# A change to a kernel

A Trainium2 kernel in raw Bass. Each change is traced through the code before it is run; then its result is given, and at the end why.

## The inputs

From the reference program:

~~~python
D_MODEL = 1024
BATCH = 1
SEQ = 512
DEPTH = 2
CONF_WIDTH = 512
CONF_KERNEL = 31
SC_WIDTH = 512
SC_KERNEL = 3
MLA_HEADS = 8
QK_NOPE = 64
QK_ROPE = 32
V_HEAD = 64
Q_LORA = 384
KV_LORA = 256
MLA_WIDTH = MLA_HEADS * V_HEAD
ROPE_THETA = 10000.0
Q_BLOCK = 128
N_BRANCH = 3
LN_EPS = 1e-5
RMS_EPS = 1e-6
DEEPNORM_ALPHA = (2 * DEPTH) ** 0.25
DEEPNORM_BETA = (8 * DEPTH) ** -0.25
ADA_SCALE = 0.5
IN_SIZES = (2 * CONF_WIDTH, CONF_WIDTH, 3 * SC_WIDTH, SC_WIDTH, Q_LORA, KV_LORA, QK_ROPE, MLA_WIDTH, N_BRANCH * D_MODEL)
D_IN = 2 * CONF_WIDTH + CONF_WIDTH + 3 * SC_WIDTH + SC_WIDTH + Q_LORA + KV_LORA + QK_ROPE + MLA_WIDTH + N_BRANCH * D_MODEL
CTX_LEN = 256
GRID_W = 64
N_MIXERS = 2
EXPAND = 2
D_INNER = EXPAND * D_MODEL
MLSTM_HEADS = 4
MLSTM_HEAD_DIM = D_INNER // MLSTM_HEADS
CHUNK = 64
CONV_K = 3
FOURIER_GROUPS = 8
FOURIER_GROUP_DIM = D_INNER // FOURIER_GROUPS
N_MLSTM_LAYERS = (DEPTH + 1) // 2
N_FOURIER_LAYERS = DEPTH // 2
EPS = 1e-6
H = MLSTM_HEADS
def setup_inputs(seed=0):
    out = dict(first_inputs(seed))
    for name, value in second_inputs(seed + 1).items():
        if name != "x":
            out[name + "_2"] = value
    return out
def setup_inputs(seed=0):
    import zlib
    import numpy as np
    out = dict(_drawn_inputs(seed))
    spreads = {}
    factors = {'b_ada': 8.0,
     'conv_a_w': 2.808,
     'conv_a_b': 8.0,
     'ln_a_g': 8.0,
     'ln_a_b': 8.0,
     'q_norm_g': 8.0,
     'kv_norm_g': 8.0,
     'w_uq': 8.0,
     'w_ukv': 4.372,
     'w_c_out': 4.558,
     'm_conv_b_2': 3.446,
     'm_b_i_2': 8.0}
    for name, (base, spread) in spreads.items():
        noise = np.random.default_rng([zlib.crc32(name.encode()), seed]).standard_normal(out[name].shape)
        drawn = base * np.exp(spread * noise) if base else spread * noise
        out[name] = __import__('jax').numpy.asarray(drawn.astype(out[name].dtype))
    for name, factor in factors.items():
        out[name] = (out[name] * factor).astype(out[name].dtype)
    return out
~~~

## The kernel

This version passes the check below. Parts that the changes do not touch are left out, as marked.

~~~python
from contextlib import ExitStack
import numpy as np
import concourse.bass as bass
from concourse import mybir
F32 = mybir.dt.float32
F32R = mybir.dt.float32r
I32 = mybir.dt.int32
ACT = mybir.ActivationFunctionType
ALU = mybir.AluOpType
AX = mybir.AxisListType.X
D = 1024
KT = D // 128
S = 512
# ... lines 14 to 22 left out
SM_SCALE = (NOPE + ROPE) ** -0.5
CTX = 256
SEQ = CTX + S
# ... lines 26 to 28 left out
MH = 4
DH = E2 // MH
NC = DH // 128
# ... lines 32 to 36 left out
POOL_PIECE = 256
# ... lines 38 to 66 left out
class Count:
# ... lines 68 to 75 left out
    def also(self, *label):
        assert label not in self.at, label
        self.at[label] = self.n
    def when(self, *label):
        return self.known[label] if self.known is not None else 1
def program(nc, io, known):
    ctx = ExitStack()
    with ctx:
# ... lines 84 to 93 left out
        R_T, R_Q, R_V, R_C = 138 * KB, 148 * KB, 180 * KB, 196 * KB
        T = 2 * KB
# ... lines 96 to 135 left out
        ident, mask, ones = (at(R_C + T + 512 * i, [128, 128]) for i in range(3))
# ... lines 137 to 144 left out
        eps_ln, eps_rms = at(o_small, [128, 1]), at(o_small + 32, [128, 1])
        scale1 = at(o_small + 64, [128, 2, KT])
        mx, nb, ri = (at(o_small + 128 + 32 * i, [128, 2]) for i in range(3))
        rs, eps_x, spare = at(o_small + 224, [128, 4]), at(o_small + 256, [128, 1]), at(o_small + 288, [128, 1])
# ... lines 149 to 156 left out
        banks = [ctx.enter_context(nc.psum_tensor(f"bank{i}", [128, 512], F32)) for i in range(8)]
        x_park = nc.dram_tensor("x_park", [KT, 128, S], F32, kind="Internal").ap()
        pe_done, act_done, dve_done = sem("pe_done"), sem("act_done"), sem("dve_done")
# ... lines 160 to 162 left out
        shift_landed, scale_landed = ([[sem(f"{n}_landed{g}{half}") for half in range(2)] for g in range(4)] for n in ("shift", "scale"))
        own_landed, first_vec_landed = sem("own_landed"), sem("first_vec_landed")
        ada_sums, ada_taken = sem("ada_sums"), sem("ada_taken")
        c_landed, vec_landed, ident_landed, causal_landed, pos_landed = (sem(f"{n}_landed") for n in ("c", "vec", "ident", "causal", "pos"))
# ... lines 167 to 186 left out
        g_F = [at((100 + 3 * i) * KB, [128, SEQ]) for i in range(2)]
        g_M = [at((106 + 3 * i) * KB, [128, SEQ]) for i in range(2)]
# ... lines 189 to 193 left out
        y_b = at(132 * KB, [128, NC, S])
# ... lines 195 to 198 left out
        g_G = at(o_acc, [128, SEQ])
        s_f = at(o_acc, [128, SEQ])
        h_c = at(164 * KB, [128, 4, DH])
        yH, yL = at(172 * KB, [128, NC, S], F32R), at(180 * KB, [128, NC, S], F32R)
        t2 = [at((188 + 2 * i) * KB, [128, S]) for i in range(4)]
        mask_b = at(R_C, [128, 128])
        m_cols = at(R_C + 512, [128, 4, 4, 8])
# ... lines 206 to 226 left out
        xc_park = nc.dram_tensor("xc_park", [MH, NC, 128, S], F32, kind="Internal").ap()
# ... lines 228 to 231 left out
        xm_back, xc_back, s_back = sem("xm_back"), sem("xc_back"), sem("s_back")
# ... lines 233 to 250 left out
        AB = {key: BASE_A + i for i, key in enumerate(A_ORDER)}
# ... lines 252 to 267 left out
        def Z_BANK(h): return 1 if h else 0
# ... lines 269 to 272 left out
        cp, ca, cd = (Count(known and known[i]) for i in range(3))
        p, a, d = cp.mark, ca.mark, cd.mark
        P, A, Dn = cp.when, ca.when, cd.when
# ... lines 276 to 302 left out
        ADA_AT = [[46 + 32 * m // len(part) for m in range(len(part))] for part in ADA_PRODUCTS]
# ... lines 304 to 306 left out
        ADA_DONE = [[max(m for m, t in enumerate(tiles) if t == k) for k in range(len(order))] for tiles, order in zip(ADA_TILE, ADA_ORDER)]
# ... lines 308 to 311 left out
        def _(sp):
# ... lines 313 to 371 left out
            for n, source in enumerate(A_SOURCE):
# ... lines 373 to 379 left out
        def _(pool):
            def low_part(b, slot):
                pool.wait_ge(weights_hi, b + 1)
                for i in range(0, BLK, POOL_PIECE):
                    part = slice(i, i + POOL_PIECE)
                    low = pool.tensor_tensor(w_lo[slot][:, part], w_raw[slot][:, part], w_hi[slot][:, part].bitcast(F32), ALU.subtract)
                low.then_inc(weights_lo, 1)
            def key_value_low(b):
                pool.wait_ge(weights_hi, b + 1)
                for n in range(4):
                    t, i = n // 2, 4 * (n % 2)
                    part = slice(POOL_PIECE * n, POOL_PIECE * (n + 1))
                    low, high = (w[b % RING][:, part].rearrange("p (h c) -> p h c", h=4) for w in (w_lo, w_hi))
                    low = pool.tensor_tensor(low, by_head(w_raw[b % RING])[:, i:i + 4, t, :], high.bitcast(F32), ALU.subtract)
                low.then_inc(weights_lo, 1)
            def key_rope_low(b):
                pool.wait_ge(weights_hi, b + 1)
                high, raw = (w[:].rearrange("p (t c) -> p t c", c=128) for w in (hi_of(b), raw_of(b)))
                for t in (0, KT // 2):
                    tiles = slice(t, t + KT // 2)
                    low = pool.tensor_tensor(high[:, tiles, 0:64], raw[:, tiles, 64:128], high[:, tiles, 64:128].bitcast(F32), ALU.subtract)
                low.then_inc(weights_lo, 1)
            for b in range(B_UKV(0)):
# ... lines 403 to 406 left out
                for i in range(0, BLK, POOL_PIECE):
                    part = slice(i, i + POOL_PIECE)
                    low = pool.tensor_tensor(lo_of(b)[:, part], raw_of(b)[:, part], hi_of(b)[:, part].bitcast(F32), ALU.subtract)
# ... lines 410 to 428 left out
            for b in range(BASE_A, BASE_B):
                low_part(b, b % RING)
                for h in range(MH):
                    for c in range(NC):
                        if (h or c < 3) and b == ((AB["x", h, 3],) * 2 + (AB["q", h, 0], AB["q", h, 1]) if h else (AB["x", 1, 0], AB["gates", 1], AB["x", 1, 2], AB["q", 0, 1]))[c]:
                            pool.wait_ge(act_done, A("xcH", h, c))
                            for i in range(0, SEQ, POOL_PIECE):
                                part = slice(i, i + POOL_PIECE)
                                low = pool.tensor_tensor(xcL[:, c, part], c_acc[c % 2][:, part], xcH[:, c, part].bitcast(F32), ALU.subtract)
# ... lines 438 to 442 left out
        def _(act):
# ... lines 444 to 466 left out
            def first_u(j):
# ... lines 468 to 470 left out
                act.activation(uH[:, j, :], x[:, j, :], ACT.Identity, bias=ada[:, 0, j:j + 1], scale=scale1[:, 0, j:j + 1])\
                    .then_inc(act_done, a(0, "uH", j))
            act.dma_start(vec[:, 0:FIRST_VEC], io["vectors"][:, 0:FIRST_VEC]).then_inc(first_vec_landed, 16)
            act.dma_start(ident[:], io["ident"]).then_inc(ident_landed, 16)
# ... lines 475 to 477 left out
            act.activation(c_t[:], c_in[:], ACT.Tanh, scale=0.5).then_inc(act_done, a("c_tanh"))
# ... lines 479 to 484 left out
            def root_ahead():
                act.activation(spare[:], eps_rms[:], ACT.Sqrt).then_inc(act_done, a())
# ... lines 487 to 494 left out
            def norm_squares(tiles, js, cols, label, tmp=tmp, ready=None):
                for j in js:
# ... lines 497 to 501 left out
                    act.activation(tmp[j % n][:, 0:cols], tiles[:, j, :], ACT.Square).then_inc(act_done, a(*label, "sq", j))
# ... lines 503 to 508 left out
            def norm_std(cols, n, label, tmp=tmp, bank=3):
                act.wait_ge(pe_done, P(*label, "sq", n - 1))
                if cols == S:
                    cols = S // 4
                act.activation(tmp[2][:, 0:cols], banks[bank][:, 0:cols], ACT.Sqrt, bias=eps_rms[:], scale=1.0 / (128 * n))\
                    .then_inc(act_done, a(*label, "std"))
            def norm_high(hi, j, cols, shift, label, tmp=tmp):
                act.wait_ge(dve_done, Dn(*label, "scaled", j))
                act.activation(hi[:, j, :], tmp[3 + j % 2][:, 0:cols], ACT.Identity, bias=shift).then_inc(act_done, a(*label, "uH", j))
            def x_source(l, i): return io["x"][i] if l == 0 else x_park[i]
            for l in range(L1):
# ... lines 520 to 554 left out
                act.activation(tmp[2][:, 0:128], banks[2][:, 0:128], ACT.Sqrt, bias=eps_rms[:], scale=1.0 / QL).then_inc(act_done, a(l, "q_std"))
# ... lines 556 to 565 left out
                act.activation(tmp[0][:], banks[2][:], ACT.Sqrt, bias=eps_rms[:], scale=1.0 / KVL).then_inc(act_done, a(l, "kv_std"))
# ... lines 567 to 587 left out
                def exp_unit():
# ... lines 589 to 597 left out
                    act.activation(prob[:, u % 2, 0:n], banks[3 + u % 2][:, 0:n], ACT.Exp, bias=nb[:, u % 2:u % 2 + 1],
                                   scale=SM_SCALE, accum_out=rs[:, u % 4:u % 4 + 1]).then_inc(act_done, a(l, "exp", u))
                def scale_unit(u):
                    n = (UNITS[u][0] + 1) * 128
                    act.wait_ge(dve_done, Dn(l, "rsum", u))
                    act.activation(prob[:, u % 2, 0:n], prob[:, u % 2, 0:n], ACT.Copy, scale=ri[:, u % 2:u % 2 + 1]).then_inc(act_done, a(l, "scaled", u))
# ... lines 604 to 609 left out
                def first_tap(j):
                    act.wait_ge(dve_done, Dn(l, "a", j))
                    act.activation(a_acc[:, j, :], a_pad[:, j, 0:S], ACT.Identity, bias=V("conv_a_b", l, j), scale=V("conv_a_w", l, j * TAPS_A))\
# ... lines 613 to 634 left out
                for j in range(NA):
                    def mid(j=j):
# ... lines 637 to 639 left out
                        act.activation(tmp[j % 2][:], banks[0][:], ACT.Tanh, scale=0.5).then_inc(act_done, a(l, "a2", j))
# ... lines 641 to 647 left out
                for j in range(NA):
                    for k, name in enumerate(("xb", "gc", "gb", "bg")):
                        def mid(j=j, k=k, name=name):
# ... lines 651 to 655 left out
                            if name == "bg":
# ... lines 657 to 660 left out
                                act.activation(tmp[0][:], banks[k % 2][:], ACT.Tanh, scale=0.5).then_inc(act_done, a(l, "bg", j))
# ... lines 662 to 665 left out
                for j in range(NA):
                    def mid(j=j):
# ... lines 668 to 672 left out
                        act.activation(tmp[0][:], banks[j % 2][:], ACT.Tanh, scale=0.5).then_inc(act_done, a(l, "ag", j))
                        split_to(B_AG(l) + j + 1 + RING)
                    units(24 + j, mid)
                for j in range(NA):
                    def mid(j=j):
                        act.wait_ge(pe_done, P(l, "cg", j))
                        act.wait_ge(dve_done, Dn(l, "csilu", j - 1) if j else Dn(l, "ag", NA - 1))
                        act.activation(tmp[0][:], banks[j % 2][:], ACT.Tanh, scale=0.5).then_inc(act_done, a(l, "cg", j))
# ... lines 681 to 685 left out
                def c_high(j):
# ... lines 687 to 689 left out
                    act.activation(cH[:, j, :], c_silu[:, j, :], ACT.Copy, scale=0.5).then_inc(act_done, a(l, "cH", j))
                def merge_gate(j, k):
# ... lines 692 to 697 left out
                    act.activation(sig[3 * c + k][:], banks[(3 * c + k) % 2][:], ACT.Tanh, scale=0.5)\
# ... lines 699 to 706 left out
                act.activation(tmp[2][:, 0:128], banks[3][:, 0:128], ACT.Sqrt, bias=eps_ln[:], scale=1.0 / WA).then_inc(act_done, a(l, "a_std"))
# ... lines 708 to 711 left out
                for j in range(NA):
# ... lines 713 to 715 left out
                    act.activation(a_acc[:, j, :], a_acc[:, j, :], ACT.Identity, bias=V("ln_a_b", l, j), scale=V("ln_a_g", l, j))\
                        .then_inc(act_done, a(l, "a_affine", j))
                    act.wait_ge(act_done, A(l, "a_affine", j))
                    act.activation(tmp[j % 2][:], a_acc[:, j, :], ACT.Tanh, scale=0.5).then_inc(act_done, a(l, "a_tanh", j))
                merge_gate(0, 2)
                for j in range(NA):
                    act.wait_ge(dve_done, Dn(l, "a_out", j))
                    act.activation(aH[:, j, :], a_acc[:, j, :], ACT.Copy, scale=0.25).then_inc(act_done, a(l, "aH", j))
# ... lines 724 to 729 left out
                for q in range(4):
# ... lines 731 to 736 left out
                    for n in range(6):
                        act.wait_ge(pe_done, P(l, "yb", 2 * q + n // 3, n % 3))
                        split_to(B_Y(l) + 9 * q + 6 + (n + 1) // 2 + RING)
                        if n >= 4:
# ... lines 741 to 743 left out
                            act.activation(mH[:, j, :], sig[3 * c][:], ACT.Copy, scale=0.5).then_inc(act_done, a(l, "mH", j))
# ... lines 745 to 775 left out
                act.activation(tmp[2][:, 0:128], banks[3 + l][:, 0:128], ACT.Sqrt, bias=eps_x[:], scale=1.0 / D).then_inc(act_done, a(l, "x_std"))
# ... lines 777 to 810 left out
            def first_taps(c):
# ... lines 812 to 816 left out
                act.activation(acc[:, 0:CTX], line_pad[c % 2][:, 0:CTX], ACT.Identity, bias=V("m_conv_b", 0, c), scale=w(3)).then_inc(act_done, a())
                act.activation(acc[:, CTX:].rearrange("p (r w) -> p r w", w=GW), grid_pad[c % 2][:, 0:GR, 0:GW], ACT.Identity,
                               bias=V("m_conv_b", 0, c), scale=w(0)).then_inc(act_done, a("first_taps", c))
# ... lines 820 to 822 left out
            def xc_high(h, c):
                act.wait_ge(dve_done, Dn("xc", h, c))
                act.dma_start(xc_park[h, c], c_acc[c % 2][:, CTX:]).then_inc(xc_parked[c % 2], 16)
# ... lines 826 to 828 left out
            def last_input():
# ... lines 830 to 844 left out
                act.dma_start(xc_park[0, 3], c_acc[1][:, CTX:]).then_inc(xc_parked[1], 16)
# ... lines 846 to 854 left out
            act.activation(spare[:], eps_rms[:], ACT.Tanh).then_inc(act_done, a())
# ... lines 856 to 882 left out
            for h in range(MH):
# ... lines 884 to 918 left out
                for e in range(NC):
                    act.wait_ge(pe_done, P("k", h, e))
                    latents, context = KEY_BANK[e % 2]
                    act.activation(kH[:, e, CTX:], banks[latents][:], ACT.Copy, scale=DH ** -0.5).then_inc(act_done, a("kH", h, e))
                    act.activation(kH[:, e, 0:CTX], banks[context][:, 0:CTX], ACT.Copy, scale=DH ** -0.5).then_inc(act_done, a("kcH", h, e))
# ... lines 924 to 946 left out
                        xc_tanh(1, 2)
                        pads(1, 3)
                    xc_high(h + 1, 2)
                    score_out(h, 2)
                    score_out(h, 3)
                    continue
                for i in range(4):
                    if i == 3:
                        act.wait_ge(dve_done, Dn("g_G_row", 1))
                        act.activation(g_G[32:40, :], g_Mb[0:8, :], ACT.Copy).then_inc(act_done, a("g_G_low"))
                    score_out(h, i)
                    if i == 0:
                        act.wait_ge(dve_done, Dn("g_abs"))
# ... lines 960 to 981 stand in the diff
                    act.wait_ge(act_done, A("g_row", h, 1))
                    for k in range(2):
                        bias = m_cols[:, i, k, 4 * k + h:4 * k + h + 1]
                        act.activation(w_dir[:, k, d0:d1], w_dir[:, k, d0:d1], ACT.Exp, bias=bias).then_inc(act_done, a())
                        spans = [(0, d0)] if k == 0 else [(0, CTX), (d1, SEQ)]
                        for lo, hi in spans:
                            if lo < hi:
                                act.activation(w_dir[:, k, lo:hi], g_row[:, k, lo:hi], ACT.Exp, bias=bias).then_inc(act_done, a())
                    ca.also("w_dir", h, i)
                def values(tiles):
                    for t in tiles:
                        act.wait_ge(pe_done, P("v_t", h, t))
                        if h and t == 0:
                            act.wait_ge(pe_done, P("pv", h - 1, 3))
                        act.activation(vH[:, t, :], banks[V_BANK[t]][:], ACT.Copy).then_inc(act_done, a("vH", h, t))
                def o_tanh(i):
                    act.wait_ge(pe_done, P("o", h, i))
                    act.wait_ge(dve_done, Dn("ya", *divmod(NC * h + i - 1, NC)) if h or i else Dn("m_cols"))
                    act.activation(t2[0][:], banks[O_BANK(h)][:], ACT.Tanh, scale=0.5).then_inc(act_done, a("o", h, i))
                    split_to(B_Z(h) + 2 * i + 1 + RING)
                def z_tanh(i):
                    act.wait_ge(pe_done, P("z", h, i))
                    act.activation(t2[1][:], banks[Z_BANK(h)][:], ACT.Tanh, scale=0.5).then_inc(act_done, a("z", h, i))
                    split_to(B_Z(h) + 2 * i + 2 + RING)
                def turned(i):
                    act.wait_ge(pe_done, P("p_t", h, i))
                    if h or i:
                        act.wait_ge(pe_done, P("pv", *divmod(4 * h + i - 1, 4)))
                    act.activation(ptH[:, 0:CTX], banks[2][:, 0:CTX], ACT.Copy).then_inc(act_done, a())
                    act.activation(ptH[:, CTX:], banks[3][:], ACT.Copy).then_inc(act_done, a("ptH", h, i))
                def y_high(c):
                    act.wait_ge(dve_done, Dn("y", h, c))
                    if h:
                        act.wait_ge(pe_done, P("out", h - 1, KT - 1))
# ... lines 1016 to 1021 stand in the diff
                z_tanh(0)
                if h == 0:
                    values((4, 5))
                turned(0)
                weights_dir(1)
                o_tanh(1)
                turned(1)
                weights_dir(2)
                z_tanh(1)
                turned(2)
                weights_dir(3)
                o_tanh(2)
                turned(3)
                z_tanh(2)
                act.wait_ge(dve_done, Dn("h_c", h, 3))
                act.activation(h_sd[:], h_mv[:, :, 1], ACT.Sqrt, bias=eps_rms[:]).then_inc(act_done, a("h_std", h))
# ... lines 1038 to 1052 left out
                for j in range(KT):
                    if j == 6 and h + 1 < MH:
                        g_rows_out(h + 1)
# ... lines 1056 to 1079 left out
            def fz_evac(g):
# ... lines 1081 to 1083 left out
                act.activation(f_b[:], banks[5][:, 0:HP], ACT.Copy, scale=V("not_first")).then_inc(act_done, a("f_b", g))
                if g + 1 == FG:
                    half_out()
                for c in range(2):
# ... lines 1088 to 1092 left out
                    act.activation(f_s[c][:], banks[c][:], ACT.Tanh, scale=0.5).then_inc(act_done, a("fz", g, c))
                    split_to(B_FZ(g) + c + 1 + RING)
            def fy_high(g):
                for c in range(2):
# ... lines 1097 to 1100 left out
                    act.activation(fyH[:, 2 * g + c, :], f_s[c][:], ACT.Copy, scale=0.5).then_inc(act_done, a("fyH", g, c))
            def half_out():
                act.wait_ge(dve_done, Dn("half_y"))
                act.activation(half_yH[:], half_t[:], ACT.Copy, scale=0.5).then_inc(act_done, a("half_yH"))
# ... lines 1105 to 1134 left out
        def _(dve):
            def wd(*label):
                dve.wait_ge(dve_done, Dn(*label) if label else cd.n)
            def wa(*label):
                dve.wait_ge(act_done, A(*label))
# ... lines 1140 to 1145 left out
            def low_of(scale, dst, src, hi, *label):
                dve.scalar_tensor_tensor(dst, src, scale, hi.bitcast(F32), ALU.mult, ALU.subtract).then_inc(dve_done, d(*label))
# ... lines 1148 to 1150 left out
            dve.memset(eps_rms[:], RMS_EPS).then_inc(dve_done, d("consts"))
# ... lines 1152 to 1162 left out
            def ada_folded(row, bias, first, n, slot):
                for m in range(4):
                    part, at = slice(32 * m, 32 * (m + 1)), 16 * slot
                    dve.tensor_tensor(ada[part, row, first:first + n], banks[7][part, at + m:at + 4 * n:4],
                                      V("b_ada", bias, first, n)[part, :], ALU.add).then_inc(dve_done, d())
            def fold_table():
                dve.tensor_tensor(fold[:, 0:32], ident[:, 0:32], ident[:, 32:64], ALU.add).then_inc(dve_done, d())
                for m in (2, 3):
                    wd()
                    dve.tensor_tensor(fold[:, 0:32], fold[:, 0:32], ident[:, 32 * m:32 * (m + 1)], ALU.add).then_inc(dve_done, d())
# ... lines 1173 to 1175 left out
            def products(block):
                l, at = divmod(block, PER_LAYER)
                before = len(ADA_PRODUCTS[0]) * l
                while made[0] < before + len(ADA_PRODUCTS[l]) and ADA_AT[l][made[0] - before] <= at:
# ... lines 1180 to 1191 left out
                    if tile == KT - 1:
                        ada_quarter(acc, slot)
                        if m == len(ADA_PRODUCTS[l]) - 1:
                            cd.also("ada_quarters", l)
# ... lines 1196 to 1221 left out
            def first_out(g):
# ... lines 1223 to 1225 left out
                shift, scale = (banks[7][:, at:at + 64:32] for at in (128, 192))
                dve.tensor_tensor(ada[:, 0, 2 * g:2 * g + 2], shift, V("b_ada", 0, 2 * g, 2), ALU.add).then_inc(dve_done, d())
                dve.tensor_tensor(scale1[:, 0, 2 * g:2 * g + 2], scale, scale1[:, 1, 2 * g:2 * g + 2], ALU.add).then_inc(dve_done, d("first_out", g))
# ... lines 1229 to 1253 left out
            def norm_recip(cols, label, tmp=tmp):
                wa(*label, "std")
                if cols == S:
# ... lines 1257 to 1259 left out
                dve.reciprocal(tmp[2][:, 0:cols], tmp[2][:, 0:cols]).then_inc(dve_done, d())
                wd()
            def norm_parts(tiles, hi, lo, js, cols, shift, label, tmp=tmp, ready=None, rstd=None):
                def low_part(j):
                    wa(*label, "uH", j)
                    dve.scalar_tensor_tensor(lo[:, j, :], tmp[3 + j % 2][:, 0:cols], shift(j), hi[:, j, :].bitcast(F32),
                                             ALU.add, ALU.subtract).then_inc(dve_done, d(*label, "uL", j))
                for j in js:
# ... lines 1268 to 1271 left out
                    dve.scalar_tensor_tensor(tmp[3 + j % 2][:, 0:cols], tiles[:, j, :], scale1[:, 1, j:j + 1],
                                             rstd[:] if rstd else tmp[2][:, 0:cols], ALU.mult, ALU.mult).then_inc(dve_done, d(*label, "scaled", j))
# ... lines 1274 to 1297 left out
            def frames():
# ... lines 1299 to 1302 left out
                cd.also("frames")
            def spread_gates(h):
# ... lines 1305 to 1310 left out
                for n, v in enumerate(parts):
# ... lines 1312 to 1315 left out
                cd.also("gate_w", h)
            for l in range(L1):
# ... lines 1318 to 1351 left out
                def turned_keys(bank):
# ... lines 1353 to 1360 left out
                    for half in (slice(64, 96), slice(96, 128)):
                        dve.tensor_tensor(tmp[2][half, :], tmp[3][64:96, :], tmp[4][64:96, :], ALU.add).then_inc(dve_done, d())
                    cd.also(l, "k_rope")
# ... lines 1364 to 1442 left out
                for j in range(NA):
# ... lines 1444 to 1467 left out
                    def mid(j=j):
# ... lines 1469 to 1472 left out
                        cd.also(l, "bsilu", j)
# ... lines 1474 to 1579 left out
            def conv(h, c, first=0, last=12):
# ... lines 1581 to 1608 left out
                if last == len(order):
                    cd.also("conv", h, c)
# ... lines 1611 to 1624 left out
            for c in range(1, NC):
                conv(0, c, 0, 3)
                if c == 3:
                    cd.also("last_line")
# ... lines 1629 to 1638 left out
            for h in range(MH):
# ... lines 1640 to 1659 left out
                for e in range(NC):
                    latents, context = KEY_BANK[e % 2]
                    wa("kcH", h, e)
                    for k, (bank, lo, hi) in enumerate(((banks[latents], CTX, SEQ), (banks[context], 0, CTX))):
# ... lines 1664 to 1688 left out
                for lo, hi in ((0, CTX), (CTX, SEQ)):
                    v = tile[0:8, lo:hi]
                    yield v if k == 0 else v[:, ::-1]
            for k in range(2):
                for op, src, dst in ((ALU.add, g_lf, g_F[k]), (ALU.max, None, g_M[k])):
                    if op is ALU.max:
                        wd()
                        G = g_G if k == 0 else g_Mb
                        dve.tensor_tensor(G[0:8, :], g_in[0:8, :], g_F[k][0:8, :], ALU.subtract).then_inc(dve_done, d("g_G_row", k))
                        src = G
                        wd()
                    last = 0.0
                    for s_v, o_v, one in zip(spans(k, src), spans(k, dst), (g_one[0:8, 0:CTX], g_one[0:8, CTX:])):
# ... lines 1702 to 1714 stand in the diff
                    wa("g_row", h, 1)
                for k, m in enumerate((mask, mask_b)):
                    dve.tensor_tensor(w_dir[:, k, d0:d0 + 128], g_row[:, k, d0:d0 + 128], m[:], ALU.add).then_inc(dve_done, d())
                cd.also("w_diag", h, i)
            def weigh(h, i):
                d0, d1 = CTX + 128 * i, CTX + 128 * (i + 1)
                if i == 0:
                    dve.wait_ge(s_back, 64 * (h + 1))
                wa("w_dir", h, i)
                for n, (k, lo, hi) in enumerate(((0, 0, d1), (1, 0, CTX), (1, d0, SEQ))):
                    dve.tensor_tensor_reduce(w_dir[:, k, lo:hi], w_dir[:, k, lo:hi], s_t[:, i, lo:hi], 1.0, 0.0,
                                             ALU.mult, ALU.add, den[:, n:n + 1]).then_inc(dve_done, d())
                wd()
# ... lines 1728 to 1731 left out
                for k in range(2):
                    dve.tensor_tensor(den[:, k:k + 1], den[:, k:k + 1], m_cols[:, i, 2 + k, 4 * k + h:4 * k + h + 1], ALU.max)\
# ... lines 1734 to 1746 left out
                cd.also("p_sum", h, i)
            for h in range(MH):
# ... lines 1749 to 1752 left out
                def gate_head(i):
                    wa("o", h, i)
                    if i == 0:
                        dve.wait_ge(xc_back, 16 * NC * (h + 1))
# ... lines 1757 to 1759 left out
                    twice_sigmoid_times(t2[1][:], t2[1][:], banks[Z_BANK(h)][:], "z_gate", h, i)
                    wd()
                    twice_sigmoid_times(y_a[:, i, :], t2[0][:], t2[1][:])
                    dve.scalar_tensor_tensor(y_b[:, i, :], y_b[:, i, :], V("m_skip", 0, n), t2[1][:], ALU.mult, ALU.mult)\
# ... lines 1764 to 1777 left out
                def head_out(c):
# ... lines 1779 to 1781 left out
                    dve.scalar_tensor_tensor(t, banks[4 + c % 2][:], V("m_ln_w", 0, NC * h + c), y_a[:, c, :], ALU.mult, ALU.mult)\
                        .then_inc(dve_done, d("h_y", h, c))
                    wd()
                    dve.tensor_tensor(t, t, y_b[:, c, :], ALU.add).then_inc(dve_done, d("y", h, c))
                    wa("yH", h, c)
                    low_of(0.25, yL[:, c, :], t, yH[:, c, :], "yL", h, c)
# ... lines 1788 to 1909 left out
        def _(pe):
# ... lines 1911 to 1917 left out
            def chunk(out, tiles, label, ends=(), middle=None):
                for n, (b, s, xh, xl) in enumerate(tiles):
# ... lines 1920 to 1928 left out
                if tiles[-1][0] in ends:
                    cp.also("block", tiles[-1][0])
# ... lines 1931 to 1935 left out
            def key_rope_chunk(l, middle):
# ... lines 1937 to 1945 left out
                cp.also("block", b)
            def first_chunks(out, b, labels, ready, xh=uH, xl=uL):
                for k in range(KT):
                    pe.wait_ge(dve_done, ready(k))
                    for n, bank in enumerate(out):
# ... lines 1951 to 1954 left out
                        if k == KT - 1:
                            mm.then_inc(pe_done, p(*labels[n]))
                            cp.also("block", b + n)
            def first_four(banks, labels):
                def step(k, n):
# ... lines 1960 to 1963 left out
                    if k == KT - 1:
                        mm.then_inc(pe_done, p(*labels[n]))
                        cp.also("block", n)
# ... lines 1967 to 1997 left out
            def spread(bank, quarters, label):
                pe.wait_ge(dve_done, Dn(*label, "rstd"))
                for j in range(4):
                    row = ident[:, 32 * j:32 * j + 1].to_broadcast([128, 32])
# ... lines 2002 to 2013 left out
            def norm_sums(js, cols, label, tmp=tmp, bank=3):
                for j in js:
# ... lines 2016 to 2020 left out
                    pe.matmul(banks[bank][:, 0:cols], ones[:], tile[:, 0:cols], start=(j == 0), stop=(j == KT - 1))\
# ... lines 2022 to 2039 left out
            def first_columns(g):
# ... lines 2041 to 2043 left out
                pe.transpose(banks[7][:, 128:256], first_rows[g][:], ident[:]).then_inc(pe_done, p("first_columns", g))
# ... lines 2045 to 2048 left out
            for l in range(L1):
# ... lines 2050 to 2101 left out
                cp.also("block", b)
                cp.also("block", b + 1)
# ... lines 2104 to 2128 left out
                def turn_unit(u):
# ... lines 2130 to 2133 left out
                    for t in range(i + 1):
                        mm = pe.transpose(banks[5][:, t * 128:(t + 1) * 128], prob[:, u % 2, t * 128:(t + 1) * 128], ident[:])
# ... lines 2136 to 2160 left out
                for j in range(NA):
                    for k, name in enumerate(("xb", "gc", "gb", "bg")):
# ... lines 2163 to 2199 left out
                cp.also(l, "a_mean")
# ... lines 2201 to 2248 left out
            def pair(b, slots, lat, con, bank_pair, label, free, end, middle=None):
# ... lines 2250 to 2253 left out
                for n, s in enumerate(slots):
# ... lines 2255 to 2261 left out
                if end:
                    cp.also("block", b)
# ... lines 2264 to 2292 left out
            def gate_x(h, c):
# ... lines 2294 to 2296 left out
                for bank, first, n in ((banks[7], CTX, S // 2), (banks[6], 0, CTX // 2)):
                    for half in range(2):
                        part = xm_f[c % 2][:, first + n * half:first + n * (half + 1)]
                        for k in range(2):
                            row = 64 * half + 32 * k
                            mm = pe.matmul(bank[row:row + 8, n * half:n * (half + 1)], gate_v[h % 2][:, c, 8 * k:8 * k + 8], part, start=False, stop=False)
# ... lines 2303 to 2327 left out
            for k in range(KT):
                pe.wait_ge(dve_done, Dn("n0", "uL", k))
                for c in range(2):
                    mm = product(banks[c][:], *w_at(AB["x", 0, c], k), uH[:, k, :], uL[:, k, :], k == 0, k == KT - 1)
                    if k == KT - 1:
                        mm.then_inc(pe_done, p("xm", 0, c))
                        cp.also("block", AB["x", 0, c])
            for c in (2, 3):
                xm(0, c, None if c == 3 else lambda: gates_of_two(0, 0))
            for h in range(MH):
# ... lines 2338 to 2346 left out
                for k in range(NC):
                    pe.wait_ge(*((xc_low, NC * h + k if h else k + 1) if h or k < 3 else (dve_done, Dn("last_low"))))
                    for e in range(3 if h else 2):
# ... lines 2350 to 2361 left out
                        if k == NC - 1:
                            mm.then_inc(pe_done, p("q", h, e))
                            if e == 1:
                                cp.also("block", b)
# ... lines 2366 to 2388 left out
                            gate_k(h, NC - 1)
                        qh, ql = qH[:, k, 128 * i:128 * (i + 1)], qL[:, k, 128 * i:128 * (i + 1)]
                        product(banks[latents][:], qh, ql, kH[:, k, CTX:], kL[:, k, CTX:], k == 0, k == NC - 1)
                        mm = product(banks[context][:, 0:CTX], qh, ql, kH[:, k, 0:CTX], kL[:, k, 0:CTX], k == 0, k == NC - 1)
                    mm.then_inc(pe_done, p("scores", h, i))
                    if more and h and i == 0:
                        xm(h + 1, 3)
            def o_chunk(h, i):
                if h or i:
                    pe.wait_ge(*((act_done, A("o", h, i - 1)) if i else (dve_done, Dn("x2", h - 1, 4))))
                else:
                    pe.wait_ge(act_done, A("s", MH - 1, 2))
                u_chunk(banks[O_BANK(h)], B_Z(h) + 2 * i, ("o", h, i))
            def z_chunk(h, i):
                if h or i:
# ... lines 2404 to 2437 stand in the diff
                        for c in range(NC):
                            mm = pe.transpose(banks[V_BANK[t]][:, 128 * c:128 * (c + 1)], xm_t[:, c, 128 * t:128 * (t + 1)], ident[:])
                        mm.then_inc(pe_done, p("v_t", h, t))
                def turn(i):
                    pe.wait_ge(dve_done, Dn("p_sum", h, i))
                    pe.wait_ge(dve_done, Dn("ptL", h, i - 1) if i else Dn("vL", h, 3))
                    for t in range(6):
                        bank, o = (banks[2], t) if t < 2 else (banks[3], t - 2)
                        mm = pe.transpose(bank[:, 128 * o:128 * (o + 1)], p_sum[:, 128 * t:128 * (t + 1)], ident[:])
                    mm.then_inc(pe_done, p("p_t", h, i))
                def weighted_values(i):
                    pe.wait_ge(dve_done, Dn("ptL", h, i))
                    pe.wait_ge(dve_done, Dn("h_c", h, i - 2) if i >= 2 else Dn("vL", h, 5))
                    for t in range(6):
                        mm = product(banks[4 + i % 2][:], ptH[:, 128 * t:128 * (t + 1)], ptL[:, 128 * t:128 * (t + 1)],
                                     vH[:, t, :], vL[:, t, :], t == 0, t == 5)
                    mm.then_inc(pe_done, p("pv", h, i))
                def turn_back(c):
                    pe.wait_ge(dve_done, Dn("h_y", h, c - 2) if c >= 2 else Dn("h_n", h, 3))
# ... lines 2457 to 2464 stand in the diff
                    o_chunk(h, 0)
                    values((4, 5))
                z_chunk(h, 0)
                turn(0)
                if h == 0:
                    values((4, 5))
                o_chunk(h, 1)
                weighted_values(0)
                turn(1)
                z_chunk(h, 1)
                weighted_values(1)
                turn(2)
                o_chunk(h, 2)
# ... lines 2478 to 2487 left out
                for c in range(NC):
                    pe.wait_ge(dve_done, Dn("yL", h, c))
                    for j in range(4):
                        b = B_W(h) + j // 2
                        if c == 0:
                            if j < 2:
                                pe.wait_ge(*((dve_done, Dn("z_gate", h, 3)) if W_BANK[j] == Z_BANK(h) else (act_done, A("o", h, 3))))
                            pe.wait_ge(weights_lo, b + 1)
                        wh, wl = w_at(b, 4 * (j % 2) + c)
                        mm = product(banks[W_BANK[j]][:], wh, wl, yH[:, c, :], yL[:, c, :], c == 0, c == NC - 1)
                        if c == NC - 1:
                            mm.then_inc(pe_done, p("out", h, j))
                            if j % 2:
                                cp.also("block", b)
                for j in range(4, KT):
                    pe.wait_ge(dve_done, Dn("x2", h, j - 4))
                    b = B_W(h) + j // 2
                    chunk(banks[W_BANK[j % 4]][:], [(b, 4 * (j % 2) + c, yH[:, c, :], yL[:, c, :]) for c in range(NC)], ("out", h, j),
                          (b,) if j % 2 else ())
                    if j == 5 and h + 1 < MH:
                        g_rows(h + 1)
# ... lines 2509 to 2526 left out
            def st2(g):
# ... lines 2528 to 2530 left out
                for bank, part, table in ((4, 0, 0), (5, 1, 4)):
                    if g == 0 and bank > 4:
                        pe.wait_ge(dve_done, Dn("f_uL", 1, bank - 5))
                    for t in range(4):
                        mm = product(banks[bank][:, 0:HP], f_yH[:, t, 128 * part:128 * (part + 1)], f_yL[:, t, 128 * part:128 * (part + 1)],
# ... lines 2536 to 2564 left out
            for j in range(KT):
# ... lines 2566 to 2582 left out
                cp.also("block", b + 1)
            sums_of_two(("nf",), f_sum, f_s[(KT - 1) % 2])
            spread(banks[3], f_rstd, ("nf",))
    return cp.at, ca.at, cd.at
# ... lines 2587 to 2591 left out
def block_of(tiles):
    b = np.zeros((128, BLK), np.float32)
    for i, t in enumerate(tiles):
        b[:, i * 128:(i + 1) * 128] = t
    return b
def layer_blocks(g, l):
# ... lines 2598 to 2600 left out
    part = {n: w[:, off[i]:off[i + 1]] for i, n in enumerate(("a", "ag", "b", "bg", "q", "kv", "kr", "cg", "mg"))}
    swap = np.r_[ROPE // 2:ROPE, 0:ROPE // 2]
    out = [block_of(t) for t in tiles_of(part["q"])] + [block_of(t) for t in tiles_of(part["kv"])]
    kr = np.zeros((D, 128), np.float32)
    kr[:, 64:96], kr[:, 96:128] = part["kr"], part["kr"][:, swap]
# ... lines 2606 to 2611 left out
    a = tiles_of(part["a"])
    for j in range(NA):
        out += [block_of(a[NA + j]), block_of(a[j])]
    b, bg = tiles_of(part["b"]), tiles_of(part["bg"])
    for j in range(NA):
        out += [block_of(b[j]), block_of(b[2 * NA + j]), block_of(b[NA + j]), block_of(bg[j])]
    out += [block_of(t) for t in tiles_of(part["ag"])] + [block_of(t) for t in tiles_of(part["cg"])]
    mg = tiles_of(part["mg"])
# ... lines 2620 to 2628 left out
def vectors_of(g):
    v = np.zeros((128, NVEC), np.float32)
    def put(name, l, cols):
        v[:cols.shape[0], VEC[name, l]:VEC[name, l] + cols.shape[1]] = cols
# ... lines 2633 to 2712 left out
def layout(inputs):
# ... lines 2714 to 2720 left out
    out = {
# ... lines 2722 to 2727 left out
        "ident": np.eye(128, dtype=np.float32),
# ... lines 2729 to 2745 left out
~~~

## The check

Each version is built for the chip and then run in the instruction-level simulator with its race detector on. The run must end, and the outputs must be finite and agree with the reference within bounds. A version can fail by a data race, a semaphore race, a deadlock, NaN or inf, wrong values, a read of memory that it has not written, or a refusal by the build. The simulator fills memory that was never written with NaN and refuses most reads of bytes that still belong to an earlier tile.

## Change 1, to the kernel above

~~~diff
--- before.py
+++ after.py
@@ -960,22 +960,25 @@
                         act.activation(g_e[0:8, :], g_e[0:8, :], ACT.Exp).then_inc(act_done, a("g_exp"))
                         act.wait_ge(act_done, A("g_exp"))
                         act.activation(g_e[0:8, :], g_e[0:8, :], ACT.Ln, bias=ones[0:8, 0:1]).then_inc(act_done, a("g_ln"))
+            act.activation(spare[:], eps_rms[:], ACT.Exp).then_inc(act_done, a())
             act.wait_ge(s_parked, 64 * MH)
             load_s(0)
-            act.wait_ge(dve_done, Dn("m_cols"))
-            act.activation(m_cols[:, :, 2:4, :], m_cols[:, :, 2:4, :], ACT.Exp, scale=-1.0).then_inc(act_done, a("guard"))
             def g_rows_out(h):
                 for k in range(2):
                     act.wait_ge(pe_done, P("g_row", h, k))
                     act.activation(g_row[:, k, CTX:], banks[4 + k][:], ACT.Copy).then_inc(act_done, a())
                     act.activation(g_row[:, k, 0:CTX], banks[2 + k][:, 0:CTX], ACT.Copy).then_inc(act_done, a("g_row", h, k))
+            g_rows_out(0)
+            act.wait_ge(dve_done, Dn("m_cols"))
+            act.activation(m_cols[:, :, 2:4, :], m_cols[:, :, 2:4, :], ACT.Exp, scale=-1.0).then_inc(act_done, a("guard"))
             for h in range(MH):
-                for c in range(NC):
-                    if h:
-                        act.wait_ge(dve_done, Dn("yL", h - 1, c))
-                    act.dma_start(y_b[:, c, :], xc_park[h, c]).then_inc(xc_back, 16)
-                if h == 0:
-                    g_rows_out(0)
+                def load_y():
+                    for c in range(NC):
+                        if h:
+                            act.wait_ge(dve_done, Dn("yL", h - 1, c))
+                        act.dma_start(y_b[:, c, :], xc_park[h, c]).then_inc(xc_back, 16)
+                if h:
+                    load_y()
                 def weights_dir(i):
                     d0, d1 = CTX + 128 * i, CTX + 128 * (i + 1)
                     act.wait_ge(dve_done, Dn("w_diag", h, i))
@@ -1016,6 +1019,8 @@
                     act.activation(yH[:, c, :], t2[2 + c % 2][:], ACT.Copy, scale=0.25).then_inc(act_done, a("yH", h, c))
                 weights_dir(0)
                 values(range(4))
+                if h == 0:
+                    load_y()
                 o_tanh(0)
                 if h:
                     values((4, 5))
@@ -1702,13 +1707,13 @@
                         dve.tensor_tensor_scan(o_v, one, s_v, last, ALU.mult, op).then_inc(dve_done, d())
                         wd()
                         last = dst[0:8, CTX - 1:CTX] if k == 0 else dst[0:8, 0:1]
-            cd.also("g_G")
+            for k in range(2):
+                dve.tensor_tensor(g_F[k][0:8, CTX:], g_F[k][0:8, CTX:], g_M[k][0:8, CTX:], ALU.add).then_inc(dve_done, d("g_m", k))
             wp("cols")
-            cols = banks[4][:, 0:128].rearrange("p (i k r) -> p i k r", i=4, k=4)
+            cols = banks[2][:, CTX:CTX + 128].rearrange("p (i k r) -> p i k r", i=4, k=4)
             dve.tensor_scalar(m_cols[:, :, 0:2, :], cols[:, :, 0:2, :], -1.0, None, ALU.mult).then_inc(dve_done, d())
             dve.tensor_copy(m_cols[:, :, 2:4, :], cols[:, :, 2:4, :]).then_inc(dve_done, d("m_cols"))
             dve.wait_ge(mask_landed, 16)
-            wa("guard")
             def diag(h, i):
                 d0 = CTX + 128 * i
                 if i == 0:
@@ -2404,34 +2409,30 @@
                     pe.wait_ge(dve_done, Dn("z_gate", h, i - 1) if i else Dn("x2", h - 1, 5))
                 u_chunk(banks[Z_BANK(h)], B_Z(h) + 2 * i + 1, ("z", h, i))
             o_chunk(0, 0)
-            pe.wait_ge(act_done, A("s", MH - 1, 3))
-            pe.wait_ge(dve_done, Dn("g_G"))
-            for i in range(4):
-                part = slice(CTX + 128 * i, CTX + 128 * (i + 1))
-                for k, rows in enumerate(g_M):
-                    o = 32 * i + 8 * k
-                    pe.transpose(banks[4][:, o:o + 8], rows[0:8, part], ident[0:8, 0:8])
-                for k, rows in enumerate(g_M):
-                    o = 32 * i + 8 * (2 + k)
-                    pe.matmul(banks[4][:, o:o + 8], g_F[k][0:8, part], ident[0:8, 0:8], start=True, stop=False)
-                    mm = pe.matmul(banks[4][:, o:o + 8], rows[0:8, part], ident[0:8, 0:8], start=False, stop=True)
-            mm.then_inc(pe_done, p("cols"))
             def g_rows(h):
-                pe.wait_ge(dve_done, Dn("h_y", h - 1, NC - 1) if h else Dn("m_cols"))
-                if h == 0:
-                    pe.wait_ge(act_done, A("g_G_low"))
+                pe.wait_ge(*((dve_done, Dn("h_y", h - 1, NC - 1)) if h else (act_done, A("g_G_low"))))
                 for k in range(2):
                     r = 32 * k + 4 * k + h
                     one_hot = ident[32 * k:32 * k + 8, r:r + 1].to_broadcast([8, 128])
                     rows = g_G[32 * k:32 * k + 8, :]
                     pe.matmul(banks[4 + k][:], one_hot, rows[:, CTX:], start=True, stop=True)
                     pe.matmul(banks[2 + k][:, 0:CTX], one_hot, rows[:, 0:CTX], start=True, stop=True).then_inc(pe_done, p("g_row", h, k))
+            pe.wait_ge(act_done, A("s", MH - 1, 3))
+            g_rows(0)
+            pe.wait_ge(dve_done, Dn("g_m", 1))
+            for i in range(4):
+                for k, rows in enumerate(g_M + g_F):
+                    o = CTX + 32 * i + 8 * k
+                    mm = pe.transpose(banks[2][:, o:o + 8], rows[0:8, CTX + 128 * i:CTX + 128 * (i + 1)], ident[0:8, 0:8])
+            mm.then_inc(pe_done, p("cols"))
             for h in range(MH):
                 def values(tiles):
                     for t in tiles:
                         if t >= 4:
                             pe.wait_ge(dve_done, Dn("vL", h, t - 4))
                         elif t >= 2:
+                            if h == 0 and t == 2:
+                                pe.wait_ge(dve_done, Dn("m_cols"))
                             pe.wait_ge(act_done, A("g_row", h, 1))
                         elif h:
                             pe.wait_ge(dve_done, Dn("x2", h - 1, 6 + t))
@@ -2457,8 +2458,6 @@
                     for i in range(4):
                         mm = pe.transpose(banks[4 + c % 2][:, 128 * i:128 * (i + 1)], h_c[:, i, 128 * c:128 * (c + 1)], ident[:])
                     mm.then_inc(pe_done, p("h_t", h, c))
-                if h == 0:
-                    g_rows(0)
                 pe.wait_ge(xm_back, 16 * NC * (h + 1))
                 values(range(4))
                 if h:
~~~

### Trace

1. The diff, hunk by hunk.
- ACT, 960: adds `activation(spare, eps_rms, Exp)`. `g_rows_out(0)` moves ahead of the `m_cols` wait and the `guard` Exp. The `y_b` loads become `load_y()`. Touches `spare`, `g_row`, banks 2 to 5, `m_cols`, `xc_back`.
- ACT, 1016: for h = 0, `load_y()` follows `values(range(4))`.
- DVE, 1702: label `g_G` goes. `g_F[k][0:8, CTX:] += g_M[k]` is added in place under label `g_m`. `cols` is read from `banks[2][:, 256:384]`. `wa("guard")` goes.
- PE, 2404: `g_rows(0)` is issued first. The `cols` table becomes 16 transposes into bank 2 behind `Dn("g_m", 1)`. `values` gains a wait on `Dn("m_cols")` at h = 0, t = 2.
- PE, 2457: the old `g_rows(0)` call goes.

2. Is the `cols` table unchanged in value? `g_M + g_F` is the list [M0, M1, F0, F1]. Offsets are `o = 256 + 32*i + 8*k`: i = 0, k = 0 gives columns 256:264, and i = 3, k = 3 gives 376:384. DVE reads 256:384 as (i=4, k=4, r=8), the same layout. Slots 2 and 3 held F + M by PSUM accumulation; now DVE adds the same fp32 pair. Each transpose is [8,128] to [128,8] in fp32, the form used before for `g_M`. Nothing accumulates, so written-bits play no part. Values agree.

3. Is the new DVE add ordered? Every scan is followed by `wd()`, so `g_F` and `g_M` are complete. Both inputs start at partition 0, which is legal. The earlier reader of `g_F[k]`, the subtract labelled `g_G_row`, is also followed by `wd()`. PE waits for `Dn("g_m", 1)`, a count that includes `g_m` 0. Any later reader of `g_F` would stand in left-out lines.

4. Is `g_rows(0)` safe this early? It reads `g_G[0:8]` and `g_G[32:40]` after `A("g_G_low")`. That ACT copy waited for `Dn("g_G_row", 1)`, which is later than `g_G_row` 0, so both row groups are written. It writes banks 4, 5, 2 and 3 after `A("s", 3, 3)`. That same wait freed bank 4 before, and bank 2, 3 and 5 writes came behind it too. The dropped wait on `Dn("m_cols")` protected bank 4 from overwrite; `cols` has left bank 4. DVE's last key reads of `KEY_BANK` precede the score products, which consume `kL`.

5. The new `spare` write on ACT. `eps_rms` was set at `consts` and is read by many earlier ACT instructions. The previous printed write of `spare` is line 846 on ACT; later self-waits such as `act.wait_ge(act_done, A("g_exp"))` pass a higher count, so the write-after-write is closed.

6. Does moving `load_y()` matter? For h = 0 the `y_b` DMAs are now issued later, behind more waits. `xc_back` still receives 16 × 4 per head, and `gate_head(0)` waits for 64 at h = 0. ACT reaches `load_y()` after `values(range(4))`, which needs PE's `v_t` 0 to 3. DVE waits for `xc_back` only after `wa("o", h, 0)`, which ACT issues after `load_y()`. No cycle arises here.

7. Is the removed `wa("guard")` needed? `guard` rewrites `m_cols[:, :, 2:4, :]`. DVE reads it in `weigh`, after `wa("w_dir", h, i)`. On ACT, `guard` precedes `weights_dir(0)`, so the `w_dir` count includes it. `diag` reads `g_row` after `wa("g_row", h, 1)` and not `m_cols`. ACT's own bias `m_cols[:, i, k, ...]`, k < 2, is behind its wait on `Dn("m_cols")`. Closed by the `w_dir` wait.

8. Deadlock? The chain runs `g_G_low` (ACT), `g_row` (PE), `g_m` (DVE), `cols` (PE), `m_cols` (DVE), `guard` (ACT), `w_diag` (DVE, needs ACT `g_row` 1), `w_dir` (ACT). ACT's `g_rows_out(0)` needs only PE's `g_row`. PE's wait on `m_cols` at t = 2 comes after its own `cols`. Each wait points backward.

9. Bank 2 now carries two tenants. The accesses for h = 0:
- PE: `matmul(banks[2][:, 0:CTX], ...)`, increment `g_row` 0, all 128 partitions.
- ACT: `wait_ge(pe_done, P("g_row", 0, 0))`, a copy from bank 4, then `activation(g_row[:, 0, 0:CTX], banks[2][:, 0:CTX], Copy)`, increment `A("g_row", 0, 0)`.
- PE: two matmuls for k = 1, `wait_ge(dve_done, Dn("g_m", 1))`, then 16 transposes into `banks[2][:, 256:384]`, all 128 partitions.
- DVE: `wp("cols")`, then two reads of `banks[2][:, 256:384]`.

10. Does anything order PE's transposes against ACT's read of bank 2? Between `g_rows(0)` and the transposes PE has one wait, on `Dn("g_m", 1)`. DVE reaches `g_m` from its scans without waiting on ACT's `g_row`; its `wa("g_row", h, 1)` stands later, in `diag`. So the transposes do not follow the read. ACT's read waits only for `P("g_row", 0, 0)`, a count below `P("cols")`, so the read does not follow the transposes. PE's first wait on `A("g_row", 0, 1)` is in `values` at t = 2, after `cols`. The pair is unordered.

11. Do disjoint columns save it? ACT reads bytes 0 to 1023 of each partition and PE writes bytes 1024 to 1535, so no byte is shared. The Trainium skill, "PSUM — Partial Sum Buffer", states that two engines on one bank and quadrant at once collide whether or not they touch the same columns, and that guards go by bank and quadrant, not by address. Both accesses cover all four quadrants of bank 2, so this is a bank conflict.

12. DVE against ACT on bank 2. DVE's reads follow `wp("cols")` only. ACT's read of `banks[2][:, 0:256]` sits behind `act.wait_ge(s_parked, 64 * MH)` and `load_s(0)`, so it may come late. Nothing printed makes DVE wait for `A("g_row", 0, 0)` before its reads, and ACT waits for `Dn("m_cols")` only after `g_rows_out(0)`. The same page counts a ScalarE read against a VectorE read as a collision. This is a second unordered pair. Before the change ACT's bank 2 read came after `m_cols`, and `cols` lived in bank 4.

13. The later reuse of bank 2. The added wait at t = 2 holds the `values` transposes until DVE has read `cols`, and `A("g_row", h, 1)` holds them until ACT has read. `turn(0)` follows both in PE order. `V_BANK` is left out, so the banks for t = 0 and 1 cannot be checked against `g_row`.

14. Weighing. Values, labels and wait cycles close in steps 2 to 8. The fault met first is the unordered PE write against ACT's read of bank 2 (step 10); the DVE against ACT pair (step 12) follows it. No semaphore orders either pair on any schedule. The open point is whether the check flags accesses by bank or only by byte, since the columns are disjoint; it names PSUM bank conflicts as races. The forecast is a data race on bank 2.

Verdict before the run: it fails with a data race (chance of passing: 30 in 100).

### Result

The version failed with a data race.

~~~text
PsumBankConflict: PSUM bank conflict (core 0): Activation READ(bank2) and the earlier DVE READ(bank2) both use PSUM bank 2, partitions 0-31, and nothing orders them: the earlier instruction is DVE instruction #1572 and engine Activation is only synchronized with DVE instructions through #1566.
Prior Instruction I-8538 : DVE TensorCopy out=[dt.float32@t174_201216_222_set+16:[[128, 128], [32, 4], [1, 16]]] in=[dt.float32@bank2_set+272:[[512, 128], [32, 4], [1, 16]]]  update:S[dve_done]++1
Current Instruction I-4002 : ACT Activation out=[dt.float32@t159_143360_207_set:[[1536, 128], [1, 256]]] in=[dt.float32@bank2_set:[[512, 128], [1, 256]], 0, 1, 0] func=ActivationFunctionType.Copy  update:S[act_done]++1
~~~

## Trying a fix

Step 12 found this pair: DVE #1572 is the `m_cols` copy at bank2+272, I-4002 ACT's read at `A("g_row", 0, 0)`. A PE wait on that count before the transposes also closes step 10, and DVE inherits it through `wp("cols")`.

~~~diff
--- before.py
+++ after.py
@@ -2420,4 +2420,5 @@
             pe.wait_ge(act_done, A("s", MH - 1, 3))
             g_rows(0)
+            pe.wait_ge(act_done, A("g_row", 0, 0))
             pe.wait_ge(dve_done, Dn("g_m", 1))
             for i in range(4):
~~~

ACT's bank 2 read now precedes PE's transposes, which precede DVE's reads. ACT reaches that read from `P("g_row", 0, 0)`, issued before the new wait, and printed code needs no `cols` first, so no cycle shows. `load_s(0)` is left out and could hold a wait; an overlap of `g_row` with scan tiles, or a fault in the later `load_y()`, could still be hidden. These risks look small. Chance of passing: 87 in 100.

The patched version passed the check.

The passing run bears out that one PE wait on `A("g_row", 0, 0)` orders the reported pair. That it orders the PE pair as well follows from the code, since no message reported that pair. The patched version was not run on a chip. This cures the fault. It gives up an overlap: the transposes, and DVE's `m_cols` behind them, now also wait until ACT has passed its wait on `s_parked` and issued `load_s(0)`. A wait on DVE alone, just before its reads of `cols`, would leave the PE pair open.

## Why change 1 failed

The Trainium skill, "PSUM — Partial Sum Buffer", decides the case: two engines on one bank and quadrant at once collide, two reads included. Before the change, `cols` lay in bank 4 and PE's `g_rows(0)` waited for `Dn("m_cols")`, which put ACT's reads behind DVE's. By that page a chip is harmed if the reads overlap in time: status 1004 and mostly wrong data for the readers (not run).

The trace in hindsight. Steps 10 to 12 decided it, and they hold; step 12 names the reported pair. Step 14 is off in "The fault met first is the unordered PE write": the message reports DVE's read against ACT's read. The PE pair of step 10 is unordered in the printed code but unreported, and the patched version orders it too. Step 14 is also off in "it names PSUM bank conflicts as races": the printed check lists a data race and a semaphore race and does not mention PSUM banks. Step 5 gives a wrong line number: lines 846 to 854 are left out, and the Tanh into `spare` stands on line 855; its conclusion is unchanged. The result settles step 14's doubt: the check goes by bank, since columns 0:256 and 272 upward share no byte. Step 4 rested on left-out lines (`score_out`, `KEY_BANK`) for the freeing of banks 2 to 5; steps 3 and 13 declared theirs.

To carry over. When a change moves data into spare columns of a PSUM bank in use, or hoists an evacuation above a wait, list every engine touching that bank and quadrant, readers included, and find the semaphore wait, or the chain of waits through another engine, that orders each pair on different engines.
